# A change to a kernel

A Trainium2 kernel in Tile. Each change is traced through the code before it is run; then its result is given, and at the end why.

## The inputs

From the reference program:

~~~python
D_MODEL = 1024
BATCH = 1
SEQ = 256
DEPTH = 1
MOBA_HEAD_DIM = 64
MOBA_HEADS = (D_MODEL // 2) // MOBA_HEAD_DIM
MOBA_WIDTH = MOBA_HEADS * MOBA_HEAD_DIM
MOBA_BLOCK = 256
MOBA_TOPK = 3
Q_BLOCK = 128
GLA_HEADS = 4
GLA_VAL_DIM = (D_MODEL // 2) // GLA_HEADS
GLA_KEY_DIM = GLA_VAL_DIM // 2
GLA_VWIDTH = GLA_HEADS * GLA_VAL_DIM
GLA_KWIDTH = GLA_HEADS * GLA_KEY_DIM
GLA_GATE_RANK = 16
GLA_GATE_TAU = 16.0
GLA_CHUNK = 64
MIX_WIDTH = MOBA_WIDTH + GLA_VWIDTH
IN_COLS = 3 * MOBA_WIDTH + 2 * GLA_KWIDTH + 2 * GLA_VWIDTH + GLA_GATE_RANK
D_FF = 256 * ((8 * D_MODEL // 3 + 255) // 256)
CONV_WIDTH = 3
ROPE_THETA = 10000.0
EPS = 1e-6
MIX_WIDTH_2 = 256
CONV_K = 3
GMLP_GROUPS = 4
GMLP_CHUNK = 128
HEAD_DIM = 64
SB_HEADS = MIX_WIDTH_2 // HEAD_DIM
FOX_HEADS = MIX_WIDTH_2 // HEAD_DIM
N_BRANCH = 4
FFN_HIDDEN = -(-8 * D_MODEL // (3 * 256)) * 256
N_IN = sum(IN_SPLIT_SIZES)
_drawn_inputs = setup_inputs
def setup_inputs(seed=0):
    out = dict(first_inputs(seed))
    for name, value in second_inputs(seed + 1).items():
        if name != "x":
            out[name + "_2"] = value
    return out
def setup_inputs(seed=0):
    import zlib
    import numpy as np
    out = dict(_drawn_inputs(seed))
    spreads = {}
    factors = {'gla_norm_g': 4.744,
     'ffn_norm_g': 3.013,
     'conv_b': 3.082,
     'gmlp_ln_g_2': 5.066,
     'gmlp_ln_b_2': 22.05,
     'fox_q_norm_g_2': 7.994,
     'fox_k_norm_g_2': 8.0,
     'b_spatial_2': 2.783,
     'norm_ffn_g_2': 2.798}
    for name, (base, spread) in spreads.items():
        noise = np.random.default_rng([zlib.crc32(name.encode()), seed]).standard_normal(out[name].shape)
        drawn = base * np.exp(spread * noise) if base else spread * noise
        out[name] = __import__('jax').numpy.asarray(drawn.astype(out[name].dtype))
    for name, factor in factors.items():
        out[name] = (out[name] * factor).astype(out[name].dtype)
    return out
~~~

## The kernel

This version passes the check below. Parts that the changes do not touch are left out, as marked.

~~~python
from contextlib import ExitStack
import numpy as np
import concourse.bass as bass
import concourse.tile as tile
from concourse import mybir
from concourse._compat import with_exitstack
F32 = mybir.dt.float32
F32R = mybir.dt.float32r
BF = mybir.dt.bfloat16
I32 = mybir.dt.int32
AF = mybir.ActivationFunctionType
ALU = mybir.AluOpType
AX = mybir.AxisListType
PSUM = bass.MemoryType.PSUM
D, T, FF = 1024, 256, 2816
KD, KF = D // 128, FF // 128
EPS = 1e-6
NEG = -1.0e30
CHUNK = 64
AHEAD = 4
WARM = 14
LEVELS = (1, 2, 4, 8, 16, 32)
N_PIECES = 12 + 4 + 22 + 11 + 11 + 16 + 4 + 4 + 22 + 11
_SM = {}
_n = 0
for _name, _w in (("g_attn", 8), ("g_ffn", 8), ("g_fin", 8), ("g_mix", 8), ("g_ffn2", 8),
                  ("w_glr", 128), ("g_gla", 4), ("conv_w", 132), ("conv_b", 44), ("conv2", 6), ("ln_g", 256),
                  ("ln_b", 256), ("b_s", 256), ("fq_g", 1), ("fk_g", 1), ("f_b", 1),
                  ("w_s", 512), ("w_f", 32)):
    _SM[_name] = (_n, _w)
    _n += _w
SM_W = _n
SM_FIRST = 40
_CS = {}
# ... lines 35 to 39 left out
CS_W = _n
@with_exitstack
def block_kernel(ctx: ExitStack, tc: tile.TileContext, xT, wst, sm_d, cs_d, lv_d, gup_d, out, dbg=None):
    nc = tc.nc
    V, S, G, PE = nc.vector, nc.scalar, nc.gpsimd, nc.tensor
    dbg = dbg or {}
    def pool(name, bufs, **kw):
        return tc.tile_pool(name=name, bufs=bufs, reuse_waits="tile", **kw)
    const = ctx.enter_context(tc.tile_pool(name="const", bufs=1))
    raws = ctx.enter_context(tc.tile_pool(name="raws", bufs=3))
    parts = ctx.enter_context(tc.tile_pool(name="parts", bufs=5))
    resid = ctx.enter_context(tc.tile_pool(name="resid", bufs=1))
    mmp = ctx.enter_context(tc.tile_pool(name="mmp", bufs=4, space=PSUM))
    atp = ctx.enter_context(tc.tile_pool(name="atp", bufs=4, space=PSUM))
    def mm_tile():
        return mmp.tile([128, 512], F32, name="mm", tag="mm")
    def at_tile():
        return atp.tile([128, 512], F32, name="at", tag="at")
    def f32(ap):
        return ap.bitcast(F32)
    X = resid.tile([128, KD, T], F32, name="X")
    sm = const.tile([128, SM_W], F32, name="sm")
    cs = const.tile([128, CS_W], F32, name="cs")
    lv = const.tile([128, len(LEVELS), 64], I32, name="lv")
    gup = const.tile([17, 256], F32, name="gup")
    nc.scalar.dma_start(out=sm[:, :SM_FIRST], in_=sm_d[:, :SM_FIRST])
    def load_x(a, b):
        nc.sync.dma_start(out=X[:, a:b, :], in_=xT[:, a:b, :])
    def late_loads():
        nc.sync.dma_start(out=cs, in_=cs_d)
        nc.sync.dma_start(out=sm[:, SM_FIRST:], in_=sm_d[:, SM_FIRST:])
        nc.sync.dma_start(out=lv, in_=lv_d)
        nc.sync.dma_start(out=gup, in_=gup_d)
    def par(name):
        o, w = _SM[name]
        return sm[:, o:o + w]
    def cst(name):
        o, w = _CS[name]
        return cs[:, o:o + w]
    ident = cst("ident")
    ones = const.tile([128, 128], F32, name="ones")
    V.memset(ones, 1.0)
    warm = const.tile([128, 1], F32, name="warm")
# ... lines 83 to 86 left out
    nones = const.tile([128, 128], F32, name="nones")
    V.memset(nones, -1.0)
    class Stream:
        def __init__(self):
            self.loaded, self.split, self.used = 0, 0, 0
            self.raw, self.hl = {}, {}
        def load_to(self, n, first=False):
            while self.loaded < min(n, N_PIECES):
                i = self.loaded
                self.raw[i] = raws.tile([128, 2048], F32, name="raw", tag="raw")
                if first:
                    for c in (0, 512):
                        nc.sync.dma_start(out=self.raw[i][:, c:c + 512], in_=wst[i][:, c:c + 512])
# ... lines 100 to 105 left out
        def split_to(self, n):
            while self.split < min(n, 2 * N_PIECES):
                i, h = divmod(self.split, 2)
                self.load_to(i + 3)
                hi = parts.tile([128, 1024], F32R, name="hi", tag="hi")
                lo = parts.tile([128, 1024], F32R, name="lo", tag="lo")
# ... lines 112 to 118 left out
        def tiles(self, n=1):
            h, t = divmod(self.used, 8)
            assert t + n <= 8
            self.split_to(h + AHEAD)
            self.used += n
            self.hl.pop(h - 1, None)
            hi, lo = self.hl[h]
            return hi[:, t * 128:(t + n) * 128], lo[:, t * 128:(t + n) * 128]
    st = Stream()
    load_x(0, 1)
    st.load_to(1, first=True)
    st.load_to(2)
    late_loads()
    identb = const.tile([128, 128], BF, name="identb")
    V.tensor_copy(identb, ident)
    causalb = const.tile([128, 128], BF, name="causalb")
    V.tensor_copy(causalb, cst("causal"))
    def mm3(ps, lh, ll, rh, rl, start, stop, **kw):
        PE.matmul(ps, lh, rh, start=start, stop=False, **kw)
        PE.matmul(ps, lh, rl, start=False, stop=False, **kw)
        PE.matmul(ps, ll, rh, start=False, stop=stop, **kw)
    def fm(ps, xh, xl, ks, start=True, stop=True, **kw):
        ks = list(ks)
        for n, k in enumerate(ks):
            wh, wl = st.tiles()
            mm3(ps, wh, wl, xh[:, k, :], xl[:, k, :], start and n == 0, stop and n == len(ks) - 1, **kw)
    def fm_pair(ps, xh, xl):
        for n, (a, k) in enumerate([(a, k) for a in range(2) for k in range(KD - 1)] + [(0, KD - 1), (1, KD - 1)]):
            wh, wl = st.tiles()
            mm3(ps[:, a * T:(a + 1) * T], wh, wl, xh[:, k, :], xl[:, k, :], n == 0, k == KD - 1,
                skip_group_check=True)
    def tm(dests, xh, xl):
        ws = [st.tiles(2) for _ in range(KD)]
        for i, ps in enumerate(dests):
            t = slice(i * 128, (i + 1) * 128)
            for k, (wh, wl) in enumerate(ws):
                mm3(ps, xh[:, k, t], xl[:, k, t], wh, wl, k == 0, k == KD - 1)
    def split_from(h, l, src):
        S.copy(h, src)
        V.tensor_tensor(l, src, f32(h), op=ALU.subtract)
    def bcast(cols, n, width, wk):
        b = wk.tile([128, n, width], F32, name="bc", tag="bc", bufs=2)
        V.tensor_copy(b, cols[:, :, None].to_broadcast([128, n, width]))
        return b.rearrange("p n w -> p (n w)")
    def rstd_cols(ssq, n, scale, wk):
        v, r, t = (wk.tile([128, n], F32, name=m, tag=m, bufs=4) for m in ("rv", "rc", "rt"))
        V.tensor_scalar(v, ssq, scale, EPS, op0=ALU.mult, op1=ALU.add)
        S.activation(r, v, AF.Sqrt)
        V.reciprocal(r, r)
        V.tensor_tensor(t, r, r, op=ALU.mult)
        V.tensor_tensor(t, t, v, op=ALU.mult)
        V.tensor_scalar(t, t, -0.5, 1.5, op0=ALU.mult, op1=ALU.add)
        V.tensor_tensor(r, r, t, op=ALU.mult)
        return r
    def token_sums(rows):
        ps = at_tile()
        for i in range(2):
            PE.matmul(ps[:, i:i + 1], rows[:, i * 128:(i + 1) * 128], ones[:, 0:1], start=True, stop=True)
        return ps[:, 0:2]
    def spread(r, wk):
        pb = at_tile()
        for i in range(2):
            b = bcast(r[:, i:i + 1], 1, 128, wk)
            PE.matmul(pb[:, i * 128:(i + 1) * 128], b, ident, start=True, stop=True)
        rb = wk.tile([128, T], F32, name="rb", tag="rb", bufs=2)
        S.copy(rb, pb[:, :T])
        return rb
    class SumSq:
        def __init__(self, wk, tag):
            self.wk, self.n = wk, 0
            self.s = wk.tile([128, T], F32, name="ss" + tag, tag="ss" + tag, bufs=1)
        def add(self, src, scale=1.0):
            if self.n == 0:
                S.activation(self.s, src, AF.Square, scale=scale)
            else:
                q = self.wk.tile([128, T], F32, name="sq", tag="sq", bufs=3)
                S.activation(q, src, AF.Square, scale=scale)
                G.tensor_tensor(self.s, self.s, q, op=ALU.add)
            self.n += 1
    def scaled(k, g, xh, xl):
        S.activation(xh[:, k, :], X[:, k, :], AF.Identity, scale=g[:, k:k + 1])
        V.scalar_tensor_tensor(xl[:, k, :], X[:, k, :], g[:, k:k + 1], f32(xh[:, k, :]), op0=ALU.mult,
                               op1=ALU.subtract)
    def normed(rb, g, xh, xl, wk):
        for k in range(KD):
            t = wk.tile([128, T], F32, name="xt", tag="xt", bufs=3)
            V.tensor_tensor(t, X[:, k, :], rb, op=ALU.mult)
            S.activation(xh[:, k, :], t, AF.Identity, scale=g[:, k:k + 1])
            V.scalar_tensor_tensor(xl[:, k, :], t, g[:, k:k + 1], f32(xh[:, k, :]), op0=ALU.mult,
                                   op1=ALU.subtract)
    bigs = ctx.enter_context(tc.tile_pool(name="bigs", bufs=1))
    def new_x():
        return (bigs.tile([128, KD, T], F32R, name="xh", tag="xh"), bigs.tile([128, KD, T], F32R, name="xl", tag="xl"))
    def new_y():
        return (bigs.tile([128, KD, T], F32R, name="yh", tag="yh"), bigs.tile([128, KD, T], F32R, name="yl", tag="yl"))
    nwk = ctx.enter_context(tc.tile_pool(name="nwk", bufs=1))
    bg = []
    def pump(n=1):
        for _ in range(n):
            for g in list(bg):
                try:
                    next(g)
                    break
                except StopIteration:
                    bg.remove(g)
    def drain(*gs):
        for g in (gs or list(bg)):
            for _ in g:
                pass
            if g in bg:
                bg.remove(g)
    def log_sig(z, wk, tag, shape, n=2):
        a = wk.tile(shape, F32, name=tag, tag=tag, bufs=n)
        S.activation(a, z, AF.Abs)
        S.activation(a, a, AF.Exp, scale=-1.0)
        S.activation(a, a, AF.Ln, bias=1.0)
        return a
    def softmax_pv(scs, pts, scale, wk, vs_, done):
        Ps = []
        for hd in range(2):
            sc = scs[hd]
            mx = wk.tile([128, 2], F32, name="mx", tag="mx", bufs=4)
            V.tensor_reduce(mx[:, 0:1], sc[:, 0:128], axis=AX.X, op=ALU.max)
            V.tensor_reduce(mx[:, 1:2], sc[:, 128:384], axis=AX.X, op=ALU.max)
            V.tensor_scalar(mx, mx, -scale, None, op0=ALU.mult)
            P = wk.tile([128, 384], F32, name="P", tag="P", bufs=3)
            sums = wk.tile([128, 2], F32, name="sums", tag="sums", bufs=4)
            for i, c in ((0, slice(0, 128)), (1, slice(128, 384))):
                S.activation(P[:, c], sc[:, c], AF.Exp, bias=mx[:, i:i + 1], scale=scale, accum_out=sums[:, i:i + 1])
            V.reciprocal(sums, sums)
            for i, c in ((0, slice(0, 128)), (1, slice(128, 384))):
                if hd:
                    V.tensor_scalar(P[:, c], P[:, c], sums[:, i:i + 1], None, op0=ALU.mult)
                else:
                    S.activation(P[:, c], P[:, c], AF.Copy, scale=sums[:, i:i + 1])
            Ps.append(P)
            yield
        PTs = []
        for hd in range(2):
            for j in range(3):
                PE.transpose(pts[hd][:, j * 128:(j + 1) * 128], Ps[hd][:, j * 128:(j + 1) * 128], ident)
            PT = wk.tile([128, 384], F32, name="PT", tag="PT", bufs=3)
            S.copy(PT, pts[hd][:, 0:384])
            PTs.append(PT)
            yield
        po = pts[0]
        for hd in range(2):
            o = po[hd * 64:(hd + 1) * 64, :T]
            PE.matmul(o, vs_[hd][0], PTs[hd][:, 0:256], start=True, stop=False, skip_group_check=True)
            PE.matmul(o[:, 128:256], vs_[hd][1], PTs[hd][:, 256:384], start=False, stop=True, skip_group_check=True)
        yield
        done(po[:, :T])
        yield
    class Boundary:
        def __init__(self, g, sums=None):
            self.g = g
            self.h, self.l = new_y()
            self.ss = SumSq(nwk, "a")
            self.s2, self.g2 = (SumSq(nwk, "b"), sums) if sums is not None else (None, None)
        def add(self, d, ps):
            V.tensor_tensor(X[:, d, :], X[:, d, :], ps, op=ALU.add)
            scaled(d, self.g, self.h, self.l)
            self.ss.add(X[:, d, :])
            if self.s2 is not None:
                self.s2.add(X[:, d, :], scale=self.g2[:, d:d + 1])
        def finish(self):
            r = rstd_cols(token_sums(self.ss.s), 2, 1.0 / D, nwk)
            self.r1 = r
            if self.s2 is not None:
                rr = nwk.tile([128, 2], F32, name="rr")
                V.tensor_tensor(rr, r, r, op=ALU.mult)
                V.tensor_tensor(rr, rr, token_sums(self.s2.s), op=ALU.mult)
                r2 = rstd_cols(rr, 2, 1.0 / D, nwk)
                r = nwk.tile([128, 2], F32, name="r12")
                V.tensor_tensor(r, self.r1, r2, op=ALU.mult)
            self.r = r
            self.rb = spread(r, nwk)
        def normed(self):
            self.xh, self.xl = new_x()
            normed(self.rb, self.g, self.xh, self.xl, nwk)
    with pool("first", 1) as wk:
        ss = SumSq(nwk, "a")
        xh, xl = new_x()
        for k in range(KD):
            scaled(k, par("g_attn"), xh, xl)
            if k == 0:
                st.split_to(1)
        for k in range(KD):
            ss.add(X[:, k, :])
        gqk = wk.tile([128, 4, T], F32, name="gqk", tag="u4")
        gq, gk = gqk[:, 0:2], gqk[:, 2:4]
        pss = []
        for n in range(2):
            pss.append(mm_tile())
            if n == 0:
                fm_pair(pss[-1], xh, xl)
                r = rstd_cols(token_sums(ss.s), 2, 1.0 / D, nwk)
                rb = spread(r, nwk)
            else:
                for j in range(2):
                    fm(pss[-1][:, j * T:(j + 1) * T], xh, xl, range(KD))
        rbb = rb[:, None, :].to_broadcast([128, 2, T])
        V.scalar_tensor_tensor(gq, pss[0].rearrange("p (a t) -> p a t", a=2), 0.125, rbb, op0=ALU.mult, op1=ALU.mult)
        V.tensor_tensor(gk, pss[1].rearrange("p (a t) -> p a t", a=2), rbb, op=ALU.mult)
        yh, yl = new_y()
        cosr = wk.tile([128, T], F32, name="cosr")
        sinr = wk.tile([128, T], F32, name="sinr")
        V.tensor_tensor(cosr, cst("cos"), rb, op=ALU.mult)
        V.tensor_tensor(sinr, cst("sin"), rb, op=ALU.mult)
        wgh = wk.tile([128, 128], F32R, name="wgh")
        wgl = wk.tile([128, 128], F32R, name="wgl")
        split_from(wgh, wgl, par("w_glr"))
        pg = at_tile()
        for k in range(KD):
            mm3(pg[:16, :T], wgh[:, k * 16:(k + 1) * 16], wgl[:, k * 16:(k + 1) * 16], xh[:, k, :], xl[:, k, :],
                k == 0, k == KD - 1)
        glr = wk.tile([17, T], F32, name="glr")
        V.memset(glr, 1.0)
        V.tensor_tensor(glr[:16], pg[:16, :T], rb[:16], op=ALU.mult)
        AT = wk.tile([128, 2, 4, 128], F32, name="AT")
        OFF = wk.tile([128, 4, 128], F32, name="OFF")
        gv = wk.tile([128, 2, 512], F32, name="gv")
        sg = wk.tile([128, 4, T], F32, name="sg")
        Gc = wk.tile([128, 2, T], F32, name="Gc")
        def gla():
            la = wk.tile([128, 2, 256], F32, name="la", tag="E", bufs=2)
            pz = at_tile()
            for i in range(2):
                PE.matmul(pz[:, i * 256:(i + 1) * 256], glr[:, i * 128:(i + 1) * 128], gup, start=True, stop=True)
            pzv = pz.rearrange("p (i f) -> p i f", i=2)
            l1 = log_sig(pzv, wk, "Dl", [128, 2, 256])
            V.scalar_tensor_tensor(la, pzv, 0.0, l1, op0=ALU.min, op1=ALU.subtract)
            yield
            pG = at_tile()
            for a in range(2):
                for i in range(2):
                    PE.matmul(pG[:, a * 256 + i * 128:a * 256 + (i + 1) * 128], la[:, i, a * 128:(a + 1) * 128],
                              cst("tri16"), start=True, stop=True)
            S.copy(Gc.rearrange("p a t -> p (a t)"), pG)
            yield
            gf, qf, kf = (t.rearrange("p a t -> p (a t)") for t in (Gc, gq, gk))
            qk = wk.tile([128, 512], F32, name="qk", tag="Kl", bufs=2)
            V.tensor_tensor(qk, qf, kf, op=ALU.mult)
# ... lines 362 to 366 left out
            dg = wk.tile([128, 8], F32, name="dg")
# ... lines 368 to 371 left out
            Qb = [wk.tile([128, 2, 2, 2, 64], F32, name=f"Qb{n}") for n in range(2)]
            for q_ in Qb:
                G.memset(q_, 0.0)
            for n, h in enumerate(LEVELS):
                Dl = wk.tile([128, 512], F32, name="Dl", tag="Dl", bufs=2)
# ... lines 377 to 381 left out
                E = wk.tile([128, 512], F32, name="E", tag="E", bufs=2)
                S.activation(E, Dl, AF.Exp)
                Kl = wk.tile([128, 512], F32, name="Kl", tag="Kl", bufs=2)
                G.tensor_tensor(Kl, kf, E, op=ALU.mult)
                qv, ev = (t.rearrange("p (x n two h) -> p x n two h", x=4, two=2, h=h) for t in (qf, E))
                Q = Qb[n % 2]
# ... lines 388 to 396 left out
                        PE.matmul(pmv[:, i, a, :], Kl[:, a * 256 + i * 128:a * 256 + (i + 1) * 128],
                                  Q[:, a, i].rearrange("p e u -> p (e u)"), start=True, stop=True)
                yield
                o = AT.rearrange("p i e (n two h) -> p (i e) n two h", two=2, h=h)[:, :, :, 1, :]
                V.copy_predicated(o, lv[:, n, None, :].to_broadcast([128, 8, 64]).rearrange(
                    "p e (n h) -> p e n h", h=h), pm.rearrange("p (e n h) -> p e n h", e=8, h=h))
                yield
            gc = Gc.rearrange("p a (i c t) -> p (a i) c t", i=2, c=2)
            last = gc[:, :, 0, 63:64]
            Dl = wk.tile([128, 512], F32, name="Dl", tag="Dl", bufs=2)
            dc = Dl.rearrange("p (x c t) -> p x c t", c=2, t=64)
            V.tensor_tensor(dc[:, :, 0, :], last.to_broadcast([128, 4, 64]), gc[:, :, 0, :], op=ALU.subtract)
            V.tensor_copy(dc[:, :, 1, :], gc[:, :, 1, :])
            E = wk.tile([128, 512], F32, name="E", tag="E", bufs=2)
            S.activation(E, Dl, AF.Exp)
            ec = E.rearrange("p (x c t) -> p x c t", c=2, t=64)
            kc, qc = (t.rearrange("p a (i c t) -> p (a i) c t", i=2, c=2) for t in (gk, gq))
            Kl = wk.tile([128, 512], F32, name="Kl", tag="Kl", bufs=2)
            kl = Kl.rearrange("p (x t) -> p x t", t=128)[:, :, :64]
            V.tensor_tensor(kl, kc[:, :, 0, :], ec[:, :, 0, :], op=ALU.mult)
            Q = Qb[0]
            for hd in range(2):
                rows = slice(hd * 64, (hd + 1) * 64)
                V.tensor_tensor(Q[rows, :, :, hd, :].rearrange("p a i t -> p (a i) t"), qc[rows, :, 1, :],
                                ec[rows, :, 1, :], op=ALU.mult)
            yield
            pm = at_tile()
            pmv = pm.rearrange("p (i a u) -> p i a u", i=2, a=2)
            for i in range(2):
                for a in range(2):
                    PE.matmul(pmv[:64, i, a, :], kl[:, a * 2 + i, :], Q[:, a, i].rearrange("p e u -> p (e u)"),
                              start=True, stop=True)
            yield
            S.copy(AT.rearrange("p i e t -> p (i e) t")[:64, :, 64:], pm[:64].rearrange("p (e u) -> p e u", e=8))
            ga = Gc.rearrange("p a (c t) -> p a c t", c=4)
            lasts = ga[:, :, :, 63:64]
            l01 = wk.tile([128, 2, 1], F32, name="l01")
            V.tensor_tensor(l01, lasts[:, :, 0, :], lasts[:, :, 1, :], op=ALU.add)
            Dl = wk.tile([128, 512], F32, name="Dl", tag="Dl", bufs=2)
            d4 = Dl.rearrange("p (a c t) -> p a c t", a=2, c=4)
            V.tensor_tensor(d4[:, :, 0, :], l01.to_broadcast([128, 2, 64]), ga[:, :, 0, :], op=ALU.subtract)
            V.tensor_tensor(d4[:, :, 1, :], lasts[:, :, 1, :].to_broadcast([128, 2, 64]), ga[:, :, 1, :],
                            op=ALU.subtract)
            V.tensor_copy(d4[:, :, 2, :], ga[:, :, 2, :])
            V.tensor_tensor(d4[:, :, 3, :], lasts[:, :, 2, :].to_broadcast([128, 2, 64]), ga[:, :, 3, :], op=ALU.add)
            E = wk.tile([128, 512], F32, name="E", tag="E", bufs=2)
            S.activation(E, Dl, AF.Exp)
            e2 = E.rearrange("p (a t) -> p a t", a=2)
            Kl = wk.tile([128, 512], F32, name="Kl", tag="Kl", bufs=2)
            k2 = Kl.rearrange("p (a t) -> p a t", a=2)[:, :, :128]
            V.tensor_tensor(k2, gk[:, :, :128], e2[:, :, :128], op=ALU.mult)
            Q2 = wk.tile([128, 2, 2, 128], F32, name="Q2")
            G.memset(Q2, 0.0)
            for hd in range(2):
                rows = slice(hd * 64, (hd + 1) * 64)
                V.tensor_tensor(Q2[rows, :, hd, :], gq[rows, :, 128:], e2[rows, :, 128:], op=ALU.mult)
            yield
            pm = at_tile()
            for a in range(2):
                PE.matmul(pm[:, a * 256:(a + 1) * 256], k2[:, a, :], Q2[:, a].rearrange("p e t -> p (e t)"),
                          start=True, stop=True)
            S.copy(OFF.rearrange("p e t -> p (e t)"), pm)
            yield
        def gla_out():
            oT = wk.tile([128, 4, T], F32, name="oT", tag="u4")
            ssq = at_tile()
            for e2_ in range(2):
                po = at_tile()
                for e in (2 * e2_, 2 * e2_ + 1):
                    o = po[:, (e % 2) * 256:(e % 2 + 1) * 256]
                    v = slice(e * 128, (e + 1) * 128)
                    PE.matmul(o[:, :128], gv[:, 0, v], AT[:, 0, e, :], start=True, stop=True)
                    PE.matmul(o[:, 128:], gv[:, 0, v], OFF[:, e, :], start=True, stop=False)
                    PE.matmul(o[:, 128:], gv[:, 1, v], AT[:, 1, e, :], start=False, stop=True)
                yield
                dst = oT[:, 2 * e2_:2 * e2_ + 2, :].rearrange("p e t -> p (e t)")
                S.copy(dst, po)
                sq = wk.tile([128, 512], F32, name="osq", tag="E", bufs=2)
                S.activation(sq, po, AF.Square)
                yield
                for e in (2 * e2_, 2 * e2_ + 1):
                    for i in range(2):
                        PE.matmul(ssq[:, e * 2 + i:e * 2 + i + 1],
                                  sq[:, (e % 2) * 256 + i * 128:(e % 2) * 256 + (i + 1) * 128], ones[:, 0:1],
                                  start=True, stop=True)
                yield
            r = rstd_cols(ssq[:, :8], 8, 1.0 / 128, wk)
            S.activation(sg, sg, AF.Silu)
            for e2_ in range(2):
                pb = at_tile()
                for n in range(4):
                    c = e2_ * 4 + n
                    b = bcast(r[:, c:c + 1], 1, 128, wk)
                    PE.matmul(pb[:, n * 128:(n + 1) * 128], b, ident, start=True, stop=True)
                yield
                o = oT[:, 2 * e2_:2 * e2_ + 2, :].rearrange("p e t -> p (e t)")
                V.tensor_tensor(o, o, pb, op=ALU.mult)
                for e in (2 * e2_, 2 * e2_ + 1):
                    V.scalar_tensor_tensor(oT[:, e, :], oT[:, e, :], par("g_gla")[:, e:e + 1], sg[:, e, :],
                                           op0=ALU.mult, op1=ALU.mult)
                    split_from(yh[:, 4 + e, :], yl[:, 4 + e, :], oT[:, e, :])
                yield
        qb = wk.tile([128, 4, 2, T], F32, name="qb")
        kT = wk.tile([128, 4, T], F32, name="kT")
        mv = wk.tile([128, 2, 512], F32, name="mv")
        def rotary(ps, a, is_q):
            p, b, c = (wk.tile([128, T], F32, name=n, tag=n, bufs=2) for n in ("rop", "rob", "roc"))
            S.copy(p, ps[:, :T])
            for o, i in ((0, 64), (64, 0)):
                V.tensor_tensor(b[o:o + 64, :], p[i:i + 64, :], sinr[i:i + 64, :], op=ALU.mult)
            G.tensor_tensor(c, p, cosr, op=ALU.mult)
            if is_q:
                G.tensor_tensor(c, c, b, op=ALU.add)
                for hd in range(2):
                    S.activation(qb[:, a, hd, :], c, AF.Copy, scale=cst("rhead")[:, hd:hd + 1])
            else:
                G.tensor_tensor(kT[:, a, :], c, b, op=ALU.add)
        def moba(a):
            pss = []
            for hd in range(2):
                ps = at_tile()
                for i, c, n in ((0, 0, 128), (1, 128, 256)):
                    PE.matmul(ps[:, c:c + n], qb[:, a, hd, i * 128:(i + 1) * 128], kT[:, a, :n],
                              start=True, stop=False, skip_group_check=True)
                    PE.matmul(ps[:, c + n - 128:c + n], identb, causalb, start=False, stop=True,
                              skip_group_check=True)
                pss.append(ps)
            yield
            vs_ = []
            for hd in range(2):
                v = slice((2 * a + hd) * 64, (2 * a + hd + 1) * 64)
                vs_.append((mv[:, 0, v], mv[:, 1, v]))
            yield from softmax_pv(pss, pss, 0.125, wk, vs_, lambda p: split_from(yh[:, a, :], yl[:, a, :], p))
        def values_into(dst):
            for c in range(2):
                ps = mm_tile()
                tm([ps[:, :256], ps[:, 256:]], xh, xl)
                for i in range(2):
                    S.activation(dst[:, i, c * 256:(c + 1) * 256], ps[:, i * 256:(i + 1) * 256], AF.Copy,
                                 scale=r[:, i:i + 1])
                pump(4)
        g_gla = gla()
        bg.append(g_gla)
        values_into(mv)
        g_moba = [moba(a) for a in range(4)]
        for a in range(4):
            for is_q in (True, False):
                ps = mm_tile()
                fm(ps[:, :T], xh, xl, range(KD))
                rotary(ps, a, is_q)
                pump(2)
            bg.append(g_moba[a])
        values_into(gv)
        drain(g_gla)
        g_go = gla_out()
        bg.append(g_go)
        for e in range(4):
            ps = mm_tile()
            fm(ps[:, :T], xh, xl, range(KD))
            V.tensor_tensor(sg[:, e, :], ps[:, :T], rb, op=ALU.mult)
            pump(3)
        drain(*g_moba)
        if "ya" in dbg:
            drain(g_go)
            for k in range(KD):
                t = wk.tile([128, T], F32, name="dbgt")
                V.tensor_tensor(t, f32(yh[:, k, :]), f32(yl[:, k, :]), op=ALU.add)
                nc.sync.dma_start(out=dbg["ya"][:, k, :], in_=t)
        accs = [mm_tile() for _ in range(4)]
        for half in range(2):
            for d in range(KD):
                a = accs[d // 2]
                fm(a[:, (d % 2) * T:(d % 2 + 1) * T], yh, yl, range(4 * half, 4 * half + 4),
                   start=(half == 0 and d % 2 == 0), stop=(half == 1), skip_group_check=True)
                if half and d % 2:
                    if d == 1:
                        nb_ = Boundary(par("g_ffn"))
                    for e in (d - 1, d):
                        nb_.add(e, a[:, (e % 2) * T:(e % 2 + 1) * T])
                pump(2)
            drain(g_go)
    if "x1" in dbg:
        nc.sync.dma_start(out=dbg["x1"], in_=X)
    def gated_ffn(nb, emit, finish):
        with pool("ffn", 1) as wk:
            hh = wk.tile([128, KF, T], F32R, name="hh")
            hl = wk.tile([128, KF, T], F32R, name="hl")
            held = []
            def hidden(ps, j):
                split_from(hh[:, j, :], hl[:, j, :], emit(ps, j, wk))
            for j in range(KF):
                ps = mm_tile()
                if j == 0:
                    fm_pair(ps, nb.h, nb.l)
                    nb.finish()
                    nb.normed()
                else:
                    x = (nb.h, nb.l) if j < 2 else (nb.xh, nb.xl)
                    for half in range(2):
                        fm(ps[:, half * T:(half + 1) * T], *x, range(KD))
                if j < 2:
                    t = wk.tile([128, 2, T], F32, name="held", tag="held", bufs=2)
                    V.tensor_tensor(t, ps.rearrange("p (a t) -> p a t", a=2),
                                    nb.rb[:, None, :].to_broadcast([128, 2, T]), op=ALU.mult)
                    hidden(t.rearrange("p a t -> p (a t)"), j)
                else:
                    hidden(ps, j)
            for d in range(KD):
                ps = mm_tile()
                fm(ps[:, :T], hh, hl, range(KF))
                finish(d, ps[:, :T], wk)
    def conv_emit(ps, j, wk):
        w = par("conv_w").rearrange("p (j t) -> p j t", t=3)
        b = par("conv_b")
        c = []
        for half in range(2):
            n = half * KF + j
            p = ps[:, half * T:(half + 1) * T]
            t = wk.tile([128, T], F32, name="cv", tag="cv", bufs=4)
            S.activation(t, p, AF.Identity, bias=b[:, n:n + 1], scale=w[:, n, 2:3])
            V.scalar_tensor_tensor(t[:, 1:], p[:, :T - 1], w[:, n, 1:2], t[:, 1:], op0=ALU.mult, op1=ALU.add)
            V.scalar_tensor_tensor(t[:, 2:], p[:, :T - 2], w[:, n, 0:1], t[:, 2:], op0=ALU.mult, op1=ALU.add)
            c.append(t)
        S.activation(c[0], c[0], AF.Silu)
        V.tensor_tensor(c[0], c[0], c[1], op=ALU.mult)
        return c[0]
    ggm = const.tile([128, KD], F32, name="ggm")
    V.tensor_tensor(ggm, par("g_fin"), par("g_mix"), op=ALU.mult)
    holder = []
    def first_end(d, ps, wk):
        if not holder:
            holder.append(Boundary(ggm, par("g_fin")))
        holder[0].add(d, ps)
    gated_ffn(nb_, conv_emit, first_end)
    nb_ = holder[0]
    with pool("second", 1) as wk:
        yh, yl = new_x()
        fr = [wk.tile([128, 2, T], F32, name="fr", tag="t2", bufs=4) for _ in range(2)]
        pss = []
        for n in range(2):
            pss.append(mm_tile())
            if n == 0:
                fm_pair(pss[-1], nb_.h, nb_.l)
                nb_.finish()
            else:
                for j in range(2):
                    fm(pss[-1][:, j * T:(j + 1) * T], nb_.h, nb_.l, range(KD))
        for n, ps in enumerate(pss):
            V.tensor_tensor(fr[n], ps.rearrange("p (a t) -> p a t", a=2),
                            nb_.rb[:, None, :].to_broadcast([128, 2, T]), op=ALU.mult)
        xh, xl, rb, r = nb_.h, nb_.l, nb_.rb, nb_.r
        rbb = rb[:, None, :].to_broadcast([128, 2, T])
        rsq = wk.tile([128, T], F32, name="rsq")
        V.tensor_tensor(rsq, rb, rb, op=ALU.mult)
        ws = wk.tile([128, 4, 128], F32, name="ws")
        G.affine_select(out=ws, in_=par("w_s").rearrange("p (g t) -> p g t", g=4), pattern=[[0, 4], [1, 128]],
                        compare_op=ALU.is_ge, fill=0.0, base=0, channel_multiplier=-1)
        wfh = wk.tile([128, 32], F32R, name="wfh")
        wfl = wk.tile([128, 32], F32R, name="wfl")
        split_from(wfh, wfl, par("w_f"))
        pf = at_tile()
        for k in range(KD):
            mm3(pf[:4, :T], wfh[:, k * 4:(k + 1) * 4], wfl[:, k * 4:(k + 1) * 4], xh[:, k, :], xl[:, k, :],
                k == 0, k == KD - 1)
        zf = wk.tile([4, T], F32, name="zf")
        V.tensor_tensor(zf, pf[:4, :T], rb[:4], op=ALU.mult)
        V.tensor_scalar(zf, zf, par("f_b")[:4], None, op0=ALU.add)
        l1 = log_sig(zf, wk, "lzf", [4, T], 1)
        V.scalar_tensor_tensor(zf, zf, 0.0, l1, op0=ALU.min, op1=ALU.subtract)
# ... lines 666 to 668 left out
        lf = wk.tile([128, 2, 4], F32, name="lf")
        V.tensor_copy(lf.rearrange("p i h -> p (i h)"), pl[:, :8])
        lfb = wk.tile([128, 2, 4, 128], F32, name="lfb")
# ... lines 672 to 677 left out
        Fq = wk.tile([128, 8], F32, name="Fq")
        V.tensor_copy(Fq, pF[:, :8])
        def proj():
            ps = mm_tile()
            for j in range(2):
                fm(ps[:, j * T:(j + 1) * T], xh, xl, range(KD))
                pump(2)
            return ps.rearrange("p (c t) -> p c t", c=2)
        q4 = wk.tile([128, 2, 2, 2, T], F32, name="q4", tag="u8a")
        G.memset(q4, 0.0)
        qf, qs = q4[:, 0], q4[:, 1]
        kv4 = wk.tile([128, 4, 2, T], F32, name="kv4", tag="u8b")
        kfx, ks, vfx, vs = (kv4[:, n] for n in range(4))
        def head_norm(src, g, dst, scale, bd):
            sq = wk.tile([128, 512], F32, name="hsq", tag="hsq", bufs=1)
# ... lines 693 to 707 left out
            gs = wk.tile([128, 1], F32, name="gs", tag="gs", bufs=2)
# ... lines 709 to 717 left out
        def fox(a):
            pss, lgs, vs_ = [], [], []
            for hd in range(2):
                e = 2 * a + hd
                ps = at_tile()
                for i, c, n in ((0, 0, 128), (1, 128, 256)):
# ... lines 724 to 732 left out
                    PE.matmul(ps[:, c + n - 128:c + n], identb, causalb, start=False, stop=True,
                              skip_group_check=True)
                pss.append(ps)
                yield
                lg = wk.tile([128, 384], F32, name="lg", tag="lg", bufs=2)
                V.tensor_scalar(lg[:, :128], ps[:, :128], Fq[:, e:e + 1], None, op0=ALU.add)
                V.tensor_scalar(lg[:, 128:], ps[:, 128:384], Fq[:, 4 + e:5 + e], None, op0=ALU.add)
                lgs.append(lg)
                v = slice(e * 64, (e + 1) * 64)
                vs_.append((vfx[:, 0, v], vfx[:, 1, v]))
                yield
            yield from softmax_pv(lgs, pss, 1.0, wk, vs_, lambda p: split_from(yh[:, 6 + a, :], yl[:, 6 + a, :], p))
        def stick(a):
            strict = cst("strict")[:, None, :].to_broadcast([128, 2, 128])
            if True:
# ... lines 748 to 751 left out
                w0 = wk.tile([128, 2, 256], F32, name="w0", tag="w0", bufs=1)
                w1 = wk.tile([128, 2, 128], F32, name="w1", tag="w1", bufs=1)
                n0 = wk.tile([128, 2, 256], F32, name="n0", tag="n0", bufs=1)
                n1 = wk.tile([128, 2, 128], F32, name="n1", tag="n1", bufs=1)
# ... lines 756 to 783 left out
                yield
                split_from(yh[:, 4 + a, :], yl[:, 4 + a, :], po[:, :T])
                yield
        def spatial(u, vt):
            ln_g, ln_b = par("ln_g"), par("ln_b")
            S.activation(vt, vt, AF.Gelu_apprx_tanh)
            S.activation(u, u, AF.Gelu_apprx_tanh)
            yield
            mv_ = wk.tile([128, 2, 2], F32, name="mv_")
            for i in range(2):
                bn = wk.tile([128, 6], F32, name="bn", tag="bn", bufs=2)
# ... lines 795 to 803 left out
            yield
            bs = par("b_s").rearrange("p (c t) -> p c t", c=2)
            for c in range(2):
                pm = at_tile()
# ... lines 808 to 813 left out
                t = wk.tile([128, 2, 128], F32, name="mx2", tag="mx2", bufs=2)
# ... lines 815 to 817 left out
                V.tensor_tensor(tf, tf, u[:, c, :], op=ALU.mult)
                split_from(yh[:, 2 + c, :], yl[:, 2 + c, :], tf)
                yield
        bg.append(head_norm(fr[0], par("fq_g"), qf, 0.125, True))
        bg.append(head_norm(fr[1], par("fk_g"), kfx, 1.0, False))
        def values(dst):
            ps = mm_tile()
            tm([ps[:, :256], ps[:, 256:]], xh, xl)
            for i in range(2):
                S.activation(dst[:, i, :], ps[:, i * 256:(i + 1) * 256], AF.Copy, scale=r[:, i:i + 1])
            pump(4)
        values(vfx)
        bg.extend([fox(0), fox(1)])
        ps = proj()
        for hd in range(2):
# ... lines 833 to 835 left out
        V.tensor_tensor(ks, ps, rbb, op=ALU.mult)
        values(vs)
        bg.extend([stick(0), stick(1)])
        w3 = par("conv2").rearrange("p (c t) -> p c t", t=3)
        ps = proj()
        cc = wk.tile([128, 2, T], F32, name="cc", tag="t2", bufs=4)
        V.tensor_tensor(cc, ps, rsq[:, None, :].to_broadcast([128, 2, T]), op=ALU.mult)
        ps = proj()
        V.tensor_tensor(cc, cc, ps, op=ALU.mult)
        cy = wk.tile([128, 2, T], F32, name="cy", tag="t2", bufs=4)
# ... lines 846 to 852 left out
        V.tensor_tensor(cy, cy, ps, op=ALU.mult)
        split_from(yh[:, 0:2, :], yl[:, 0:2, :], cy)
        vt = wk.tile([128, 2, T], F32, name="vt", tag="t2", bufs=4)
        values(vt)
        ps = proj()
        u = wk.tile([128, 2, T], F32, name="u", tag="t2", bufs=4)
        V.tensor_tensor(u, ps, rbb, op=ALU.mult)
        bg.append(spatial(u, vt))
        rb1 = spread(nb_.r1, nwk)
        for k in range(KD):
            V.scalar_tensor_tensor(X[:, k, :], X[:, k, :], par("g_fin")[:, k:k + 1], rb1, op0=ALU.mult, op1=ALU.mult)
        if "x2" in dbg:
            nc.sync.dma_start(out=dbg["x2"], in_=X)
        mh = wk.tile([128, KD, T], F32R, name="mh", tag="u8a")
        ml = wk.tile([128, KD, T], F32R, name="ml", tag="u8b")
        gates = {}
        def gate(d):
            gates[d] = wk.tile([128, 4, T], F32, name="gate", tag="gate", bufs=4)
            for n2 in range(2):
                ps = proj()
                g = gates[d][:, 2 * n2:2 * n2 + 2, :]
                V.tensor_tensor(g, ps, rbb, op=ALU.mult)
        def branch(d):
            g = gates.pop(d)
            S.activation(g, g, AF.Sigmoid)
            for n2 in range(2):
                ps = mm_tile()
                for n in (2 * n2, 2 * n2 + 1):
                    fm(ps[:, (n % 2) * T:(n % 2 + 1) * T], yh, yl, (2 * n, 2 * n + 1))
                t = g[:, 2 * n2:2 * n2 + 2, :]
                V.tensor_tensor(t, t, ps.rearrange("p (c t) -> p c t", c=2), op=ALU.mult)
            V.tensor_tensor(g[:, 0:2, :], g[:, 0:2, :], g[:, 2:4, :], op=ALU.add)
            V.tensor_tensor(g[:, 0, :], g[:, 0, :], g[:, 1, :], op=ALU.add)
            split_from(mh[:, d, :], ml[:, d, :], g[:, 0, :])
        LAG = 3
        for d in range(LAG):
            gate(d)
        drain()
        if "yb" in dbg:
            for k in range(KD):
                t = wk.tile([128, T], F32, name="dbgt")
                V.tensor_tensor(t, f32(yh[:, k, :]), f32(yl[:, k, :]), op=ALU.add)
                nc.sync.dma_start(out=dbg["yb"][:, k, :], in_=t)
        for d in range(KD):
# ... lines 897 to 899 left out
        for d in range(KD):
            ps = mm_tile()
            fm(ps[:, :T], mh, ml, range(KD))
            if d == 0:
                nb_ = Boundary(par("g_ffn2"))
            nb_.add(d, ps[:, :T])
    if "x3" in dbg:
        nc.sync.dma_start(out=dbg["x3"], in_=X)
    def swiglu_emit(ps, j, wk):
        t = wk.tile([128, T], F32, name="cv", tag="cv", bufs=4)
        S.activation(t, ps[:, :T], AF.Silu)
        V.tensor_tensor(t, t, ps[:, T:], op=ALU.mult)
        return t
    def second_end(d, ps, wk):
        V.tensor_tensor(X[:, d, :], X[:, d, :], ps, op=ALU.add)
        nc.sync.dma_start(out=out[:, d, :], in_=X[:, d, :])
    gated_ffn(nb_, swiglu_emit, second_end)
    assert st.used == 16 * N_PIECES, st.used
def _constants():
    c = np.zeros((128, CS_W), np.float32)
    def put(name, a):
        o, w = _CS[name]
        c[:, o:o + w] = a
# ... lines 923 to 943 left out
def _tiles(w):
    k, n = w.shape
    return w.reshape(k // 128, 128, n // 128, 128).transpose(2, 0, 1, 3)
def _pieces(t):
    t = t.reshape(-1, 16, 128, 128)
    return t.transpose(0, 2, 1, 3).reshape(-1, 128, 2048)
def _first(t):
    t = t.reshape(-1, 8, 128, 128)
    a, b = t[0], t[1]
    return np.concatenate([a[:7], b[:7], a[7:], b[7:], t[2:].reshape(-1, 128, 128)])
def _halves(t):
    return t.reshape(8, 8, 128, 2, 2, 32).transpose(0, 1, 2, 4, 3, 5)
def _tokens(w):
    k, n = w.shape
    return w.reshape(k // 128, 128, n // 256, 256).transpose(2, 1, 0, 3).reshape(-1, 128, 2048)
def _rows(v):
    return v.reshape(-1, 128).T
def _layout(i):
    i = {k: np.asarray(v) for k, v in i.items()}
    sm = np.zeros((128, SM_W), np.float32)
    def put(name, a):
        o, w = _SM[name]
        sm[:, o:o + w] = a
    w = i["w_in"][0]
    w2 = i["w_in_2"][0]
    put("g_attn", _rows(i["attn_norm_g"][0]))
    put("g_ffn", _rows(i["ffn_norm_g"][0]))
    put("g_fin", _rows(i["final_norm_g"]))
    put("g_mix", _rows(i["norm_mix_g_2"][0]))
    put("g_ffn2", _rows(i["norm_ffn_g_2"][0]))
    put("g_gla", i["gla_norm_g"][0].T)
    put("conv_w", i["conv_w"][0].reshape(3, 44, 128).transpose(2, 1, 0).reshape(128, 132))
    put("conv_b", _rows(i["conv_b"][0]))
# ... lines 977 to 981 left out
    put("fq_g", np.tile(i["fox_q_norm_g_2"][0], 2)[:, None])
    put("fk_g", np.tile(i["fox_k_norm_g_2"][0], 2)[:, None])
# ... lines 984 to 987 left out
    def cols(m, a, n):
        return m[:, a:a + n]
    up, fin = i["w_ffn_up"][0], i["w_ffn_in_2"][0]
    def paired(m):
        t = _tiles(m).reshape(2, KF, KD, 128, 128)
        return t.transpose(1, 0, 2, 3, 4)
# ... lines 994 to 1002 left out
    for d in range(lag):
        seq.append(g[d])
    for d in range(8):
        if d + lag < 8:
            seq.append(g[d + lag])
        seq.append(b[d])
    parts = [
        _pieces(_first(_tiles(cols(w, 1536, 512)))),
# ... lines 1011 to 1036 left out
def kernel(**inputs):
    import concourse.bacc as _bacc
    from concourse.bass_utils import run_bass_kernel_spmd as _run
    arrays = _layout(inputs)
    nc = _bacc.Bacc("TRN2", target_bir_lowering=False, num_devices=1)
    args = [nc.dram_tensor(n, a.shape, mybir.dt.from_np(a.dtype), kind="ExternalInput").ap() for n, a in arrays.items()]
    o = nc.dram_tensor("out", (128, KD, T), F32, kind="ExternalOutput").ap()
    with tile.TileContext(nc) as tc:
        block_kernel(tc, *args, o)
    r = _run(nc, [arrays], core_ids=[0])
    got = np.asarray(r.results[0]["out"])
    return np.ascontiguousarray(got.transpose(1, 0, 2).reshape(D, T).T)[None]
~~~

## The check

Each version is built for the chip and then run in the instruction-level simulator with its race detector on. The run must end, and the outputs must be finite and agree with the reference within bounds. A version can fail by a data race, a semaphore race, a deadlock, NaN or inf, wrong values, a read of memory that it has not written, or a refusal by the build. The simulator fills memory that was never written with NaN and refuses most reads of bytes that still belong to an earlier tile. Tile gives a tile its slot at its first write; tiles of one tag take their slots in the order in which the code first writes them, while other ready work may be reordered; a deadlock over slots is found when the kernel is built.

## Change 1, to the kernel above

~~~diff
--- before.py
+++ after.py
@@ -549,7 +549,7 @@
         values_into(gv)
         drain(g_gla)
         g_go = gla_out()
-        bg.append(g_go)
+        bg.insert(0, g_go)
         for e in range(4):
             ps = mm_tile()
             fm(ps[:, :T], xh, xl, range(KD))
~~~

### Trace

1. The diff has one hunk. `bg.append(g_go)` becomes `bg.insert(0, g_go)`, so the `gla_out` generator sits at the front of the background list, not behind the `moba` generators. No shape, tag or operand changes. What moves is the place in program order of gla_out's instructions, which touch `oT` (tag "u4"), `ssq`/`po`/`pb` (tag "at", 4 PSUM slots), `osq` (tag "E"), `sg`, and `yh`/`yl` rows 4 to 7.

2. How does `pump` choose? `for g in list(bg): try: next(g); break`. It always steps the first generator that is not exhausted. With g_go at index 0, each pump after the insertion steps g_go until it ends.

3. What was pending at that point? Pumps so far: `values_into(mv)` 2×4 = 8, the rotary loop 8×2 = 16, `values_into(gv)` 8, giving 32. The printed yields of `gla` are 2 + 6×2 + 4 = 18, with parts left out. Each `moba` yields 1 + 2 + 2 + 1 + 1 = 7 times. By the printed count 14 pumps went to two mobas, so about two remained, worth 14 steps. In the passing order the 12 pumps of the sg loop go to these, and g_go starts only after all four sg writes. The insertion removes that delay.

4. Is `oT` safe on the slot of `gqk` (tag "u4", one buffer)? `drain(g_gla)` precedes the insertion, and gla's reads of gq and gk are all traced by then. Tile orders the reuse behind them. `gv`, `AT` and `OFF` are also written by then: values_into(gv) and the drained gla come first. These inputs hold.

5. Can the "at" slots jam? gla_out holds ssq plus one po or pb at a time, later pairs following released ones. By the printed count no moba is suspended in mid-use; even one suspended with its two tiles makes 2 + 2 = 4, which fits a pool of 4 that gives out free slots. The printed lines show no cycle.

6. Does gla_out read anything that the surrounding loop is still producing? It does read `sg`: `S.activation(sg, sg, AF.Silu)` covers all of [128, 4, 256]. The only earlier writer is `V.tensor_tensor(sg[:, e, :], ps[:, :T], rb, op=ALU.mult)`, one row per trip, followed by `pump(3)`.

7. Walk of the loop. gla_out yields three times per `e2_` in its first loop: after the PV matmuls, after the Square, after the ssq matmuls.
   - e=0: sg row 0 is written; steps 1 to 3 finish e2_=0.
   - e=1: sg row 1 is written; steps 4 to 6 finish e2_=1.
   - e=2: sg row 2 is written; step 7 runs `rstd_cols`, then `S.activation(sg, sg, AF.Silu)`, then pb for e2_=0. Row 3 of sg has no writer so far. Steps 8 and 9 follow: rows 0 and 1 of oT are multiplied, then pb for e2_=1.
   - e=3: sg row 3 is written only now, raw; step 10 multiplies oT rows 2 and 3 by sg rows 2 and 3. Pump 11 meets StopIteration and falls through to a moba.

8. Could Tile reorder the row 3 write in front of the Silu? Dependencies follow trace order: the Silu is traced before the e=3 write, so that write is a write after the Silu's read and waits for it. The slot of sg exists from the e=0 write, but row 3's 1024 bytes per partition have never been filled under that name. `sg` has its own tag in pool "first", and no printed line gives those bytes a value. The Silu therefore reads unwritten memory on every schedule.

9. What would follow if execution went on? The NaN of row 3 is overwritten at e=3 by the raw gate, so row 3 enters `oT[:, 3, :]` without Silu: gate z in place of z·sigmoid(z). yh/yl row 7 would be finite but wrong. That fault comes after the unwritten read.

10. Remaining consumers: `drain(*g_moba)` still finishes the mobas before the half=0 matmuls read yh rows 0 to 3. `drain(g_go)` finds an exhausted generator, and `if g in bg` guards the removal. Nothing fails there.

11. Weighing: the certain first fault is the Silu over `sg` one trip before its row 3 is written; the missing Silu on row 3 is second, and a NaN on the way is only the symptom of the first. The forecast is a read of never-written memory.

Verdict before the run: it reads memory that it has not written, or goes out of bounds (chance of passing: 3 in 100).

### Result

The version read memory that it had not written, or went out of bounds.

~~~text
RuntimeError: Attempt to read data for sbuf tensor sg_370 (id: 63) accessed memory that's partially uninitialized
~~~

## Trying a fix

Step 8 of the trace found this fault: sg_370 is the tile `sg`, and "partially uninitialized" is its row 3 at the early `S.activation(sg, sg, AF.Silu)`. The repair activates each row where the loop writes it, which also keeps row 3 from staying raw.

~~~diff
--- before.py
+++ after.py
@@ -482,5 +482,4 @@
                 yield
             r = rstd_cols(ssq[:, :8], 8, 1.0 / 128, wk)
-            S.activation(sg, sg, AF.Silu)
             for e2_ in range(2):
                 pb = at_tile()
@@ -555,4 +554,5 @@
             fm(ps[:, :T], xh, xl, range(KD))
             V.tensor_tensor(sg[:, e, :], ps[:, :T], rb, op=ALU.mult)
+            S.activation(sg[:, e, :], sg[:, e, :], AF.Silu)
             pump(3)
         drain(*g_moba)
~~~

Rows 0 and 1 are consumed at step 8, in trip e=2, and rows 2 and 3 at step 10, after trip e=3 has written and activated row 3. Every read now follows its row's Silu, and `bg.insert(0, g_go)` stays. No tile is added. The margin is one pump, since step 9 ends trip e=2. A moba suspended with two "at" tiles still fits beside ssq and one po, so a slot deadlock is unlikely. Chance of passing: 93 in 100.

The patched version passed the check.

The run confirms that activating each row of `sg` right after its write clears the unwritten read; the patched version was not run on a chip. The patch cures the fault: the program now computes the Silu of all four rows. It gives up none of the change and adds no wait on later rows. The order still rests on the yield count: with `pump(4)` in that loop, step 10 would fall in trip e=2, before row 3 exists.

## Why change 1 failed

The rule comes from the message and the stated check: a read such as this activation's, of bytes that no instruction has written, is refused.

In the original kernel `bg.append(g_go)` left `moba` work ahead: 14 printed steps against the loop's 12 pumps, then `drain(*g_moba)`.

A chip would be harmed too (not run): by trace order the e=3 write lands after the Silu, so call 10 gates `oT[:, 3, :]` with raw values lacking Silu.

The trace in hindsight. Step 7 decided it, and its call count holds. Recounted, the second loop of `gla_out` adds 4 yields to the first loop's 6, so call 10 is the last and pump 11 meets StopIteration, as stated. The printed tally of 32 pumps, 18 gla yields and 7 per `moba` also holds. Step 3, and the slot count in step 5, rest partly on left-out lines of `gla`; extra yields there would leave more `moba` work pending, without touching step 7. The result settles step 8: nothing unseen fills `sg`. The second fault, raw row 3 in step 9, is absent from the patched version, where each row's Silu follows its write and call 10 comes after the last of them.

To carry over. When a change moves a generator forward in a cooperative work list, count its yields against the pumps and check that each read, whole-tile ones such as the Silu over `sg` above all, is traced after the last of the row writes it needs from the loop that pumps it.
